# A change to a kernel

A Trainium2 kernel in raw Bass. Each change is traced through the code before it is run; then its result is given, and at the end why.

## The inputs

From the reference program:

~~~python
D_MODEL = 1024
BATCH = 1
SEQ = 512
DEPTH = 1
DEC_BATCH = 8
DEC_SEQ = 16
PAST_LEN = 512
CHUNK = 64
N_MEM = 256
EPS = 1e-6
GDN_HEADS = 4
GDN_DK = 128
GDN_DV = 128
GDN_CONV = 4
GDN_QK = GDN_HEADS * GDN_DK
GDN_V = GDN_HEADS * GDN_DV
GDN_CONV_DIM = 2 * GDN_QK + GDN_V
SC_DIM = 256
SC_GROUPS = 4
SC_CONV = 3
SB_HEADS = 4
SB_DH = 64
SB_W = SB_HEADS * SB_DH
SB_BLOCK = 128
D_MIX = GDN_V + SC_DIM + SB_W
IN_SIZES = (GDN_QK, GDN_QK, GDN_V, GDN_V, GDN_HEADS, GDN_HEADS,
            SC_DIM, SC_DIM, SC_DIM, SB_W, SB_W, SB_W)
D_IN = 2 * GDN_QK + 2 * GDN_V + 2 * GDN_HEADS + 3 * SC_DIM + 3 * SB_W
MEM_HEADS = 4
MEM_DH = 128
MEM_W = MEM_HEADS * MEM_DH
D_FF = 2816
FFN_CONV = 3
kernel_name = "hybrid_streaming_encoder_step"
F32 = jnp.float32
~~~

The reference program's inputs, by name, type and shape:

~~~text
x_prompt: float32 [1, 512, 1024]
x_sample: float32 [8, 16, 1024]
mem_prompt: float32 [1, 256, 1024]
state_gdn: float32 [1, 8, 4, 128, 128]
cache_gdn_conv: float32 [1, 8, 3, 1536]
cache_sc_conv: float32 [1, 8, 2, 256]
cache_sb_k: float32 [1, 8, 512, 4, 64]
cache_sb_v: float32 [1, 8, 512, 4, 64]
cache_mem_k: float32 [1, 8, 256, 4, 128]
cache_mem_v: float32 [1, 8, 256, 4, 128]
cache_ffn_conv: float32 [1, 8, 2, 2816]
norm_mix_g: float32 [1, 1024]
w_in: float32 [1, 1024, 3592]
gdn_conv_w: float32 [1, 4, 1536]
gdn_A_log: float32 [1, 4]
gdn_dt_bias: float32 [1, 4]
gdn_norm_g: float32 [1, 128]
sc_conv_w: float32 [1, 3, 256]
sc_norm_g: float32 [1, 256]
sb_norm_g: float32 [1, 256]
w_mix_out: float32 [1, 1024, 1024]
norm_mem_g: float32 [1, 1024]
mem_in_norm_g: float32 [1, 1024]
w_mq: float32 [1, 1024, 512]
w_mk: float32 [1, 1024, 512]
w_mv: float32 [1, 1024, 512]
mq_norm_g: float32 [1, 128]
mk_norm_g: float32 [1, 128]
w_mo: float32 [1, 512, 1024]
norm_ffn_g: float32 [1, 1024]
w_gate: float32 [1, 1024, 2816]
w_up: float32 [1, 1024, 2816]
ffn_conv_w: float32 [1, 3, 2816]
w_down: float32 [1, 2816, 1024]
~~~

## The kernel

This version passes the check below. Parts that the changes do not touch are left out, as marked.

~~~python
import concourse.bass as bass
from concourse import mybir
from contextlib import ExitStack
F32 = mybir.dt.float32
F32R = mybir.dt.float32r
ALU = mybir.AluOpType
ACT = mybir.ActivationFunctionType
AX = mybir.AxisListType
P = 128
D_MODEL, SEQ, DEC_BATCH, DEC_SEQ, PAST_LEN = 1024, 512, 8, 16, 512
KD = D_MODEL // P
TOK = SEQ + DEC_BATCH * DEC_SEQ
PT = SEQ // P
NT = TOK // P
HALF = TOK // 2
N_MEM, EPS = 256, 1e-6
HEADS, DK = 4, 128
GDN_DIM = 3 * HEADS * DK
SC_DIM, SB_W, SB_DH = 256, 256, 64
D_IN = 3592
D_FF = 2816
FT = D_FF // P
GAB = 2048
SCOL = GAB + 2 * HEADS
CKCOL = SCOL + 3 * SC_DIM + SB_W
PAD = 3
NEG = -1.0e30
RING = 6
BLK = 2048
LEVELS = 7
XIN = 4
SAMPLE_LEVELS = 4
LANE_SIZES = (("w8", 64), ("cacheT", 288), ("cacheS", 32), ("gmk", 128), ("gcw", 48), ("scw", 6), ("gout", 8), ("gmq", 1),
              ("dtb", 4), ("alog", 4))
LANE_AT = {}
LANES = 0
# ... lines 37 to 42 stand in the diff
R2 = R1 + 2 * KD * TOK * 4
R3 = R2 + 6 * BLK * 4
R5 = R3 + FT * TOK * 4
def hybrid_step(nc, A, O):
    ctx = ExitStack()
    with ctx:
        at_r5 = [R5]
        def at(name, shape, offset, dt=F32):
            return nc.alloc_sbuf_tensor_at(name, shape, dt, offset=offset)
        def keep(name, shape, dt=F32):
            n = 4
            for s in shape[1:]:
                n *= s
            t = at(name, shape, at_r5[0], dt)
            at_r5[0] += (n + 31) // 32 * 32
            return t
        def sem(name):
            return ctx.enter_context(nc.semaphore(name))
        def spread(ap, axis, shape):
            return ap.unsqueeze(axis).to_broadcast(shape)
        xres = at("xres", [P, NT, D_MODEL], R0)
        mhi = at("mhi", [P, KD, N_MEM], R0, F32R)
        mlo = at("mlo", [P, KD, N_MEM], R0 + KD * N_MEM * 4, F32R)
        scr = [at(f"scr{n}", [P, HEADS, P], R0 + 2048 * n) for n in range(10)]
        att_a = [at(f"att_a{n}", [P, 640], R0 + 7712 * n) for n in range(2)]
        att_m = [at(f"att_m{n}", [P, 648], R0 + 7712 * n + 2560) for n in range(2)]
        att_t = [at(f"att_t{n}", [P, 640], R0 + 7712 * n + 5152) for n in range(2)]
# ... lines 70 to 85 stand in the diff
        rG = [at(f"rG{n}", [P, TOK], R3 + (20 + n) * TOK * 4) for n in range(2)]
        mxhi = at("mxhi", [P, KD, TOK], R3 + 4 * TOK * 4, F32R)
        mxlo = at("mxlo", [P, KD, TOK], R1, F32R)
        sqA = [at(f"sqA{n}", [P, TOK], R0 + 2560 * n) for n in range(2)]
        rA = [at(f"rA{n}", [P, TOK], R0 + 5120 + 2560 * n) for n in range(2)]
        gT = at("gT", [8, TOK], R3 + 51200)
        sqM = [at(f"sqM{n}", [P, TOK], R3 + 30720 + 2560 * n) for n in range(2)]
        rM = [at(f"rM{n}", [P, TOK], R3 + 35840 + 2560 * n) for n in range(2)]
        wraw = [at(f"wraw{n}", [P, BLK], R2 + BLK * 4 * n) for n in range(2)]
        whi = [at(f"whi{n}", [P, BLK], R2 + BLK * 4 * (2 + n), F32R) for n in range(2)]
        wlo = [at(f"wlo{n}", [P, BLK], R2 + BLK * 4 * (4 + n), F32R) for n in range(2)]
        qkvz = at("qkvz", [P, 16, TOK], R3)
        cq = at("cq", [P, 2, TOK], R3 + 16 * TOK * 4)
        yb = at("yb", [P, 2, TOK], R3 + 18 * TOK * 4)
        kT = at("kT", [P, 2, TOK], R3 + 20 * TOK * 4)
        xin = [at(f"xin{n}", [P, D_MODEL], R3 + (0, 4096, 40960, 45056)[n]) for n in range(XIN)]
        xn = [at(f"xn{n}", [P, D_MODEL], R3 + 8192 + 4096 * n) for n in range(2)]
        junk = at("junk", [P, D_MODEL], R3 + 16384)
        gmix = at("gmix", [P, D_MODEL], R3 + 20480)
        gmin = at("gmin", [P, D_MODEL], R3 + 24576)
        qm = at("qm", [P, HEADS, TOK], R3)
        omhi = at("omhi", [P, HEADS, TOK], R3 + 10240, F32R)
        omlo = at("omlo", [P, HEADS, TOK], R3 + 20480, F32R)
        gmem = at("gmem", [P, D_MODEL], R3 + 30720)
        xn2 = [at(f"xn2{n}", [P, D_MODEL], R3 + 34816 + 4096 * n) for n in range(2)]
        junk2 = at("junk2", [P, D_MODEL], R3 + 43008)
        gffn = at("gffn", [P, D_MODEL], R3 + 47104)
        probs = [at(f"probs{n}", [P, HEADS, N_MEM], R3 + 30720 + 4096 * n) for n in range(2)]
        probT = [at(f"probT{n}", [P, HEADS, 2, P], R3 + 38912 + 4096 * n) for n in range(2)]
        stsb = at("stsb", [P, 2, HEADS, P], R3 + 51200)
        act = at("act", [P, FT, TOK], R3)
        ckv = keep("ckv", [P, NT, 512])
        smp_v, smp_kb, smp_kd, smp_w, smp_ws = [at(f"smp{n}", [P, HEADS, P], R5 + 2048 * n) for n in range(5)]
        yc = keep("yc", [P, 2, TOK])
        scC = at("scC", [P, 2, TOK], at_r5[0] - 2 * TOK * 4)
        mkout = at("mkout", [P, 2, 512], at_r5[0] - 2 * TOK * 4)
        memkT = keep("memkT", [P, HEADS, N_MEM])
# ... lines 123 to 137 left out
        w8hi = keep("w8hi", [P, KD, 8], F32R)
        w8lo = keep("w8lo", [P, KD, 8], F32R)
        lanes = keep("lanes", [P, LANES])
        epsc = keep("epsc", [P, 1])
        nA = keep("nA", [P, HEADS])
        def lane(name, *dims):
            c, n = LANE_AT[name]
            v = lanes[:, c:c + n]
            return v.rearrange("p (a b) -> p a b", b=dims[-1]) if len(dims) == 2 else v
        w8raw, cacheT, cacheS = lane("w8", KD, 8), lane("cacheT", 12, 24), lane("cacheS", 2, 16)
        gmk, gcw, scw = lane("gmk", DK), lane("gcw", 12, 4), lane("scw", 2, 3)
        gout, gmq, dtb, alog = lane("gout", 8), lane("gmq", 1), lane("dtb", HEADS), lane("alog", HEADS)
        stat = keep("stat", [P, 3, 40])
        mstat = keep("mstat", [P, 4, NT, HEADS])
        gba = keep("gba", [P, NT, 8])
        beta = keep("beta", [P, NT, HEADS])
        gdec = keep("gdec", [P, NT, HEADS])
        gtmp = keep("gtmp", [P, 4, NT, HEADS])
        gcs = keep("gcs", [P, NT, 3, HEADS])
        kdec = keep("kdec", [P, NT, HEADS])
        bege = keep("bege", [P, NT, HEADS])
        etot = keep("etot", [P, NT, HEADS])
        etotS = keep("etotS", [P, HEADS, DEC_BATCH])
        cst = keep("cst", [P, 12, 27])
        scst = keep("scst", [P, 2, 18])
        qbl = at("qbl", [P, 2, DEC_BATCH, 32], R0 + 15456)
        flanes = at("flanes", [P, FT * 19], R5)
        fcw = flanes[:, 0:FT * 3].rearrange("p (a b) -> p a b", b=3)
        cacheF = flanes[:, FT * 3:FT * 19].rearrange("p (a b) -> p a b", b=16)
        fcst = at("fcst", [P, FT, 18], R5 + 1696)
        assert at_r5[0] <= 229344, at_r5[0]
        bank = [ctx.enter_context(nc.psum_tensor(f"bank{b}", [P, 512], F32)) for b in range(8)]
        bank_full = [sem(f"bank_full{b}") for b in range(8)]
        bank_free = [sem(f"bank_free{b}") for b in range(8)]
        w_loaded = [sem(f"w_loaded{n}") for n in range(2)]
        s = {n: sem(n) for n in (
# ... lines 174 to 183 stand in the diff
            return t[:, :, :].rearrange("p a b -> p (a b)")
        def quad(b):
            return bank[b][:, :].rearrange("p (a b) -> p a b", a=4)
        def conv_s(t):
            return t[:, PAD + SEQ:PAD + SEQ + DEC_BATCH * (PAD + DEC_SEQ)].rearrange("p (b t) -> p b t", b=DEC_BATCH)
        def tri(i):
            return uptri if i < PT else up16
        def mixed(f):
            return qkvz[:, f, :] if f < 4 else yb[:, f - 4, :] if f < 6 else yc[:, f - 6, :]
        def dest1(n, mem, x):
            return mem[:, :, n * P:(n + 1) * P] if n < 2 else x[:, :, (n - 2) * P:(n - 1) * P]
        def at_banks(n):
            return 1 if SB_ITEMS[n][0] == "p" else 2
        turns = [0] * 8
        use = {}
        ring_at = [0, 0]
        ksteps = [0]
        ends = {}
        def filled(eng, key):
            b, n = use[key]
            eng.wait_ge(bank_full[b], n)
            return b
        def evacuated(eng, key):
            b, n = use[key]
            eng.wait_ge(bank_free[b], n)
        def passed(eng, key):
            kind, what = ends[key]
            if kind == "bank":
                filled(eng, what)
            else:
                eng.wait_ge(s["kstep"], what)
        blocks = []
        def cols(w, c0, n=256):
            blocks.append((w[:, c0:c0 + n].rearrange("(k p) c -> p k c", p=P), KD, n))
            return len(blocks) - 1
        def rows(w, k0, nk, c0):
            blocks.append((w[k0 * P:(k0 + nk) * P, c0:c0 + 512].rearrange("(k p) c -> p k c", p=P), nk, 512))
            return len(blocks) - 1
        B_MK = [rows(A["w_mk"], k, 4, 0) for k in (0, 4)]
        B_MV = [rows(A["w_mv"], k, 4, 0) for k in (0, 4)]
        B_CQ = cols(A["w_in"], SCOL + 3 * SC_DIM)
        B_CK = [rows(A["w_in"], k, 4, CKCOL) for k in (0, 4)]
        B_SB, B_SC, B_SX = [cols(A["w_in"], SCOL + SC_DIM * n) for n in range(3)]
        B_QKV = [cols(A["w_in"], 256 * n) for n in range(6)]
        B_Z = [cols(A["w_in"], 256 * n) for n in (6, 7)]
        B_OUT = [[rows(A["w_mix_out"], k, 4, 512 * h) for k in (4, 0)] for h in range(2)]
        B_MQ = [cols(A["w_mq"], 256 * n) for n in range(2)]
        B_MO = [[rows(A["w_mo"], 0, 4, 512 * h)] for h in range(2)]
        B_GU = [(cols(A["w_gate"], 256 * n), cols(A["w_up"], 256 * n)) for n in range(FT // 2)]
        B_DN = [[rows(A["w_down"], k, min(4, FT - k), 512 * h) for k in range(0, FT, 4)] for h in range(2)]
# ... lines 234 to 237 left out
        NI = 20
# ... lines 239 to 241 left out
        WOVEN = [(name, i, c) for name, i in [("sC", B_SC), ("sx", B_SX)] + [(("qkv", n), b) for n, b in enumerate(B_QKV)]
                 for c in range(2)]
        N_P = len(WOVEN)
# ... lines 245 to 247 left out
        def _(pe):
# ... lines 249 to 352 left out
            def scores(n):
                kind, x, i = SB_ITEMS[n]
                if kind == "p":
                    hp, h2 = divmod(x, 2)
# ... lines 357 to 359 left out
                    T.matmul(bank[b][:, 0:w], cq[r, hp, i * P:(i + 1) * P], kT[r, hp, 0:w], start=True, stop=False)
# ... lines 361 to 365 left out
                for b2 in range(2):
                    bt = 2 * x + b2
                    pe.wait_ge(s[f"kc_loaded{bt}"], 16)
                    for hp in range(2):
                        g = 2 * b2 + hp
                        r = slice(32 * g, 32 * g + 32)
                        last = T.matmul(bank[zo][r, :], qbl[:, hp, bt, :], kTs[bt][:, hp, :], start=True, stop=True)
                        if g == 3:
                            done(last, ("z", n, 0))
                        last = T.matmul(bank[zn][r, 0:P], qbl[:, hp, bt, :], kT[:, hp, SEQ:TOK], start=True, stop=True)
                        if g == 3:
                            done(last, ("z", n, 1))
            def turn_probs(n):
                kind, x, i = SB_ITEMS[n]
                pe.wait_ge(s["A_ready"], n + 1)
                nb = i + 1 if kind == "p" else 5
                lo = 640 - nb * P
                for g in range((nb + 3) // 4):
                    b = take(("AT", n, g))
                    for j in range(4 * g, min(nb, 4 * g + 4)):
                        ins = T.transpose(bank[b][:, (j % 4) * P:(j % 4 + 1) * P],
                                          att_a[n % 2][:, lo + j * P:lo + (j + 1) * P], ident[:, :])
                    done(ins, ("AT", n, g))
            oc = {}
            def values(n):
                kind, x, i = SB_ITEMS[n]
                for g in range(1 if kind == "p" else 2):
                    evacuated(pe, ("AT", n, g))
                a = att_t[n % 2]
                if kind == "p":
                    hp, h2 = divmod(x, 2)
                    if h2 == 0 and i == 0:
                        oc[hp] = take(("oc", hp), long=True)
                    for j in range(i + 1):
                        ins = T.matmul(bank[oc[hp]][64 * h2:64 * h2 + 64, i * P:(i + 1) * P],
                                       ckv[:, j, 256 + 64 * x:320 + 64 * x], a[:, j * P:(j + 1) * P],
                                       start=(j == 0), stop=(j == i))
                    if h2 == 1 and i == PT - 1:
                        done(ins, ("oc", hp))
                        ends[("av", n)] = ("bank", ("oc", hp))
                    else:
                        step(ins, ("av", n))
                    return
                if x == 0:
# ... lines 410 to 421 stand in the diff
                if x == 3 and b2 == 1:
                    done(ins, ("oc", 2))
                    ends[("av", n)] = ("bank", ("oc", 2))
                elif b2 == 1:
                    step(ins, ("av", n))
            pe.wait_ge(s["ident_ready"], 1)
            def turn1(n):
                turn_rows("norm1", n, xn[n % 2], n + 1)
            def mleft(h, k):
                return mhi[:, k, :], mlo[:, k, :]
            turn1(0)
            turn1(1)
            for n in range(2):
                for g in range(2):
                    evacuated(pe, ("norm1", n, g))
            down("mk", 0, B_MK, mleft, 2, behind=lambda i: turn1(2 + i))
            down("mv", 0, B_MV, mleft, 2, behind=lambda i: turn1(2 + i))
            turn1(6)
            for t in range(2):
                evacuated(pe, ("mk", 0, t))
                b = take(("memkT", t))
                for h in range(HEADS):
                    ins = T.transpose(bank[b][:, h * P:(h + 1) * P], mkout[:, t, h * P:(h + 1) * P], ident[:, :])
                done(ins, ("memkT", t))
            for n in range(2, 2 + NT):
                for g in range(2):
                    evacuated(pe, ("norm1", n, g))
            across(("cq", 0), B_CQ, hhi, hlo)
            pe.wait_ge(s["w8_ready"], 2)
            for h in range(2):
                b = take(("gates", h))
                hs = slice(h * HALF, (h + 1) * HALF)
                for k in range(KD):
                    T.matmul(bank[b][0:8, 0:HALF], w8hi[:, k, :], hhi[:, k, hs], start=(k == 0), stop=False)
                    T.matmul(bank[b][0:8, 0:HALF], w8hi[:, k, :], hlo[:, k, hs], start=False, stop=False)
                    ins = T.matmul(bank[b][0:8, 0:HALF], w8lo[:, k, :], hhi[:, k, hs], start=False, stop=(k == KD - 1))
# ... lines 458 to 468 left out
            for hp in range(2):
                for g, ts in enumerate(((0, 1, 2, 3), (4,))):
                    b = take(("kT", hp, g))
                    for j, t in enumerate(ts):
                        ins = T.transpose(bank[b][:, j * P:(j + 1) * P], ckv[:, t, hp * P:(hp + 1) * P], ident[:, :])
                    done(ins, ("kT", hp, g))
            pe.wait_ge(s["consts"], 1)
            for n, (name, i, c) in enumerate(WOVEN):
                across(name, i, hhi, hlo, (c,))
                if n == 0:
                    for hp in range(2):
                        for g in range(2):
                            evacuated(pe, ("kT", hp, g))
# ... lines 482 to 493 left out
            for j in range(4):
                across(("z", j // 2), B_Z[j // 2], hhi, hlo, (j % 2,))
                if j == 0:
                    turn_probs(N_P - 1)
                    values(N_P - 2)
                elif j == 1:
                    values(N_P - 1)
# ... lines 501 to 505 left out
            scores(N_P)
            for n in range(N_P, NI + 1):
                if n + 1 < NI:
                    scores(n + 1)
                if n < NI:
                    turn_probs(n)
                if n >= N_P + 1:
# ... lines 513 to 545 left out
            for i in range(NT):
                pe.wait_ge(s["xt0_ready"], i + 1)
# ... lines 548 to 555 left out
            for l in range(1, LEVELS):
                if l == LEVELS - 1:
                    turn_vk(PT)
                for i in TILES_AT[l]:
                    pe.wait_ge(s["lm_ready"], LM_ORDER.index((l, i)) + 1)
                    evacuated(pe, ("X", l - 1, i))
                    b = take(("Y", l, i))
                    for h in range(HEADS):
                        ins = T.matmul(bank[b][:, h * P:(h + 1) * P], scr[4 + LM_ORDER.index((l, i)) % 2][:, h, :],
# ... lines 565 to 579 left out
            def w_part(i):
                evacuated(pe, ("dX", (LEVELS if i < PT else SAMPLE_LEVELS) - 1, i))
                pe.wait_ge(s["kd_ready"], 1 if i == PT else i + 2)
# ... lines 583 to 701 left out
            def mem_scores(i):
                for g in range(2):
                    b = take(("ms", i, g))
                    for j in range(2):
                        h = 2 * g + j
                        ins = T.matmul(bank[b][:, j * N_MEM:(j + 1) * N_MEM], qm[:, h, i * P:(i + 1) * P], memkT[:, h, :],
                                       start=True, stop=True)
                    done(ins, ("ms", i, g))
            def mem_probs(i):
                pe.wait_ge(s["prob_ready"], i + 1)
# ... lines 712 to 727 left out
            sT = [take(("sT", nb), long=True) for nb in range(2)]
            def sample_scores(bt):
                pe.wait_ge(s[f"mc_loaded{bt}"], 16)
                for nb in range(2):
                    for h in range(HEADS):
                        c0 = h * P + DEC_SEQ * bt
                        ins = T.matmul(bank[sT[nb]][:, c0:c0 + DEC_SEQ], kmT[bt][:, h, nb * P:(nb + 1) * P],
                                       qm[:, h, SEQ + DEC_SEQ * bt:SEQ + DEC_SEQ * (bt + 1)], start=True, stop=True)
                    if bt == DEC_BATCH - 1:
                        done(ins, ("sT", nb))
                if bt < DEC_BATCH - 1:
                    step(ins, ("sT", bt))
                else:
                    ends[("sT", bt)] = ("bank", ("sT", 1))
            mem_scores(0)
            for i in range(PT):
                if i + 1 < PT:
                    mem_scores(i + 1)
                sample_scores(2 * i)
                mem_probs(i)
                sample_scores(2 * i + 1)
                if i >= 1:
                    mem_values(i - 1)
            mem_values(PT - 1)
            for nb in range(2):
                evacuated(pe, ("sT", nb))
            for g in range(2):
                b = take(("ms", PT, g))
                for j in range(2):
                    for nb in range(2):
                        ins = T.transpose(bank[b][:, (2 * j + nb) * P:(2 * j + nb + 1) * P], stsb[:, nb, 2 * g + j, :],
                                          ident[:, :])
                done(ins, ("ms", PT, g))
            def mem_out(n):
                evacuated(pe, ("om", n))
                for half in range(2):
                    rows_tile("mo", half, B_MO[half], lambda h, k: (omhi[:, k, :], omlo[:, k, :]), n)
            def turn_norm3(n):
                turn_rows("norm3", n, xn3[n % 2], 2 + 2 * NT + n + 1)
            mem_out(0)
            mem_out(1)
            mem_probs(PT)
            for g in range(2):
# ... lines 771 to 777 stand in the diff
                        ins = T.matmul(bank[b][:, c0:c0 + DEC_SEQ], mkraw[bt][:, nb, h * P:(h + 1) * P],
                                       probT[PT % 2][:, h, nb, DEC_SEQ * bt:DEC_SEQ * (bt + 1)],
                                       start=(nb == 0), stop=(nb == 1))
                if bt == DEC_BATCH - 1:
                    done(ins, ("om", PT))
                n, kk = 2 + bt // 4, bt % 4
                if kk == 0:
                    evacuated(pe, ("om", n))
                for half in range(2):
                    b2 = take(("mo", half, n)) if kk == 0 else use[("mo", half, n)][0]
                    wh, wl = wv(whi, B_MO[half][0]), wv(wlo, B_MO[half][0])
                    tt = slice(n * P, (n + 1) * P)
                    T.matmul(bank[b2][:, :], omhi[:, kk, tt], wh[:, kk, :], start=(kk == 0), stop=False)
                    T.matmul(bank[b2][:, :], omhi[:, kk, tt], wl[:, kk, :], start=False, stop=False)
                    last = T.matmul(bank[b2][:, :], omlo[:, kk, tt], wh[:, kk, :], start=False, stop=(kk == 3))
                    if kk == 3:
                        done(last, ("mo", half, n))
            turn_norm3(0)
            turn_norm3(1)
            turn_norm3(2)
            mem_out(4)
            turn_norm3(3)
            for n in range(3):
                for g in range(2):
                    evacuated(pe, ("norm3", n, g))
            across_half(("gate", 0), B_GU[0][0], 0)
            turn_norm3(4)
            across_half(("up", 0), B_GU[0][1], 0)
            for n in range(3, NT):
                for g in range(2):
                    evacuated(pe, ("norm3", n, g))
            across_half(("gate", 0), B_GU[0][0], 1)
            across_half(("up", 0), B_GU[0][1], 1)
            for j in range(1, FT // 2):
                across(("gate", j), B_GU[j][0], hhi, hlo)
                across(("up", j), B_GU[j][1], hhi, hlo)
            def ready_a(h, k):
                pe.wait_ge(s["alo_ready"], FT * h + k + 1)
            def left_a(h, k):
                n = (FT * h + k) % KD
                return hhi[:, n, :], hlo[:, n, :]
            down("dn", 0, B_DN[0], left_a, NT, ready_a)
            down("dn", 1, B_DN[1], left_a, NT, ready_a)
        @block.sync
        def _(sp):
            D = sp.dma_start
            def load_w(i):
                if i >= 2:
                    sp.wait_ge(s["w_lo_ready"], i - 1)
                D(wv(wraw, i), blocks[i][0]).then_inc(w_loaded[i % 2], 16)
            def load_rows(n):
                if n >= XIN:
                    sp.wait_ge(s["xn_ready"], n - XIN + 1)
                src = A["mem_prompt"][n * P:(n + 1) * P, :] if n < 2 else \
                    A["x_prompt"][(n - 2) * P:(n - 1) * P, :] if n < 2 + PT else A["x_sample"]
                D(xin[n % XIN][:, :], src).then_inc(s[f"x_loaded{n % XIN}"], 16)
            load_w(0)
            load_rows(0)
            D(gmin[:, :], A["mem_in_norm_g"].partition_broadcast(P)).then_inc(s["gmin_loaded"], 16)
            load_rows(1)
            load_rows(2)
            D(gmix[:, :], A["norm_mix_g"].partition_broadcast(P)).then_inc(s["gmix_loaded"], 16)
            load_w(1)
            load_rows(3)
            load_rows(4)
            load_w(2)
# ... lines 844 to 849 stand in the diff
                    for t in range(2):
                        evacuated(sp, ("mk", 0, t))
                    D(O["p_mem_k"].rearrange("(t p) c -> p t c", p=P), mkout[:, :, :]).then_inc(s["out_mk"], 16)
                    for t in range(2):
                        evacuated(sp, ("mv", 0, t))
                    D(O["p_mem_v"].rearrange("(t p) c -> p t c", p=P), memv[:, :, :]).then_inc(s["out_mv"], 16)
                if i == B_QKV[1]:
                    for t in range(NT):
                        evacuated(sp, ("ck", 0, t))
                    for col, name in ((0, "sb_k"), (256, "sb_v")):
# ... lines 860 to 893 stand in the diff
                D(stS[:, bt, :, :], A["state_gdn"][bt].rearrange("h k v -> k h v")).then_inc(s["st_loaded"], 16)
            for i in B_OUT[1]:
                load_w(i)
            evacuated(sp, ("dS", PT - 1))
            D(O["p_gdn_state"].rearrange("h k v -> k h v"), stP[(PT - 1) % 2][:, :, :]).then_inc(s["out_pstate"], 16)
            for h in range(HEADS):
                for g in range(2):
                    evacuated(sp, ("dSs", h, g))
            for bt in range(DEC_BATCH):
                D(O["s_gdn_state"][bt].rearrange("h k v -> k h v"), stS[:, bt, :, :]).then_inc(s["out_sstate"], 16)
            sp.wait_ge(s["ylo_ready"], 8)
            D(xres[:, 0:PT, :], A["x_prompt"].rearrange("(t p) c -> p t c", p=P)).then_inc(s["xres_loaded"], 16)
# ... lines 906 to 921 stand in the diff
            D(O["ffn_conv"], fcst[:, :, :]).then_inc(s["out_frows"], 16)
            for i in range(B_DN[0][0] + 2, NB):
                load_w(i)
            for half in range(2):
                for t in range(NT):
                    evacuated(sp, ("dn", half, t))
                    c = slice(512 * half, 512 * half + 512)
                    dst = O["y_prompt"][t * P:(t + 1) * P, c] if t < PT else O["y_sample"][:, c]
                    D(dst, xres[:, t, c]).then_inc(s["out_y"], 16)
            for name, n in (("out_sb", 4), ("out_mk", 1), ("out_mv", 1), ("out_rows", 2), ("out_frows", 1),
                            ("out_pstate", 1), ("out_sstate", DEC_BATCH), ("out_y", 2 * NT)):
                sp.wait_ge(s[name], 16 * n)
        @block.gpsimd
        def _(pool):
            G = nc.gpsimd
            chain = [0]
            def link(ins):
                chain[0] += 1
                ins.then_inc(s["pool_chain"], 1)
                pool.wait_ge(s["pool_chain"], chain[0])
            sel = G.affine_select
            G.memset(epsc[:, :], EPS).then_inc(s["eps_ready"], 1)
            link(G.memset(ident[:, :], 0.0))
            sel(out=ident[:, :], in_=ident[:, :], compare_op=ALU.not_equal, fill=1.0, base=0, pattern=[[-1, P]],
                channel_multiplier=1).then_inc(s["ident_ready"], 1)
            def cut_lo(i):
                pool.wait_ge(s["w_hi_ready"], i + 1)
                G.tensor_tensor(wv(wlo, i), wv(wraw, i), wv(whi, i).bitcast(F32), ALU.subtract)\
                    .then_inc(s["w_lo_ready"], 1)
            for i in range(4):
                cut_lo(i)
            pool.wait_ge(s["w8_ready"], 1)
            G.tensor_tensor(w8lo[:, :, :], w8raw[:, :, :], w8hi[:, :, :].bitcast(F32), ALU.subtract)\
                .then_inc(s["w8_ready"], 1)
            cut_lo(4)
            cut_lo(5)
            for t, v in ((ones, 1.0), (negm, NEG), (newm, 0.0), (own8, 1.0), (same16, 1.0)):
# ... lines 959 to 998 left out
            def decays(i):
                pool.wait_ge(s["dt_ready"], i + 1)
                if i >= 2:
                    pool.wait_ge(s["lt_ready"], i - 1)
# ... lines 1003 to 1005 left out
            for i in range(NT):
# ... lines 1007 to 1010 left out
                G.tensor_tensor(XT[:, i, :, :], spread(ident[:, :], 1, [P, HEADS, P]), XT[:, i, :, :], ALU.subtract)\
                    .then_inc(s["xt0_ready"], 1)
            for n, (l, i) in enumerate(LM_ORDER):
                if n >= 2:
                    filled(pool, ("Y",) + LM_ORDER[n - 2])
                G.tensor_tensor(scr[4 + n % 2][:, :, :], LT[:, i, :, :], spread(lmask[:, l, :], 1, [P, HEADS, P]),
                                ALU.mult).then_inc(s["lm_ready"], 1)
# ... lines 1018 to 1034 left out
        def _(act_e):
# ... lines 1036 to 1042 left out
            def cut_hi(i):
                e.wait_ge(w_loaded[i % 2], 16 * (i // 2 + 1))
                if i >= 2:
                    passed(e, i - 2)
# ... lines 1047 to 1133 left out
            def sb_turned(n):
                if n >= 2:
                    passed(e, ("av", n - 2))
# ... lines 1137 to 1157 left out
            for hp in range(2):
                for g, (c0, w) in enumerate(((0, SEQ), (SEQ, P))):
                    b = filled(e, ("kT", hp, g))
                    V(kT[:, hp, c0:c0 + w], bank[b][:, 0:w], ACT.Copy).then_inc(bank_free[b], 1)
            def to_yc(hp):
                b = filled(e, ("oc", hp))
                V(yc[:, hp, 0:SEQ], bank[b][:, :], ACT.Copy).then_inc(bank_free[b], 1)
# ... lines 1165 to 1186 left out
            for j in range(4):
# ... lines 1188 to 1190 left out
                if j == 0:
                    sb_turned(N_P - 1)
# ... lines 1193 to 1210 left out
            sb_in(N_P)
            for n in range(N_P, NI):
                if n + 1 < NI:
# ... lines 1214 to 1228 left out
            filled(e, ("z", NI - 1, 1))
# ... lines 1230 to 1232 left out
            for h2 in range(2):
                r = slice(64 * h2, 64 * h2 + 64)
                for hp in range(2):
                    src = bank[b][r, 256 * hp:256 * hp + 256].rearrange("p (b q t) -> p b q t", b=DEC_BATCH, q=2)[:, :, h2, :]
                    ins = V(yc[r, hp, SEQ:TOK].rearrange("p (b t) -> p b t", b=DEC_BATCH), src, ACT.Copy)
            ins.then_inc(bank_free[b], 1)
            for i in range(NT):
# ... lines 1240 to 1244 left out
                if i >= 2:
                    e.wait_ge(s["lt_ready"], i - 1)
# ... lines 1247 to 1344 left out
            def soft(i):
                e.wait_ge(s["max_ready"], i + 1)
                if i >= 2:
                    filled(e, ("pT", i - 2, 1))
                for h in range(HEADS):
                    b = filled(e, ("ms", i, h // 2)) if h % 2 == 0 else b
                    ins = V(probs[i % 2][:, h, :], bank[b][:, (h % 2) * N_MEM:(h % 2 + 1) * N_MEM], ACT.Exp,
# ... lines 1352 to 1361 left out
            def om_part(i):
                b = filled(e, ("om", i))
                V(omhi[:, :, i * P:(i + 1) * P], quad(b), ACT.Copy).then_inc(s["om_hi"], 1)
# ... lines 1365 to 1372 left out
            b = filled(e, ("sT", 0))
# ... lines 1374 to 1388 left out
            for j in range(FT // 2):
                for c in range(2):
                    ct = 2 * j + c
                    if ct >= 2:
                        e.wait_ge(s["ffn_conv"], ct - 1)
# ... lines 1394 to 1402 left out
                for c in range(2):
                    ct = 2 * j + c
                    e.wait_ge(s["ffn_conv"], ct + 1)
                    V(act[:, ct, :], act[:, ct, :], ACT.Silu).then_inc(s["ffn_silu"], 1)
                cut_hi(29 + 2 * j)
            nxt = B_DN[0][0] + 2
            for n in range(2 * FT):
                half, k = divmod(n, FT)
                if n >= KD:
                    passed(e, ("dn",) + divmod(n - KD, FT))
# ... lines 1413 to 1416 left out
                V(hhi[:, n % KD, :], act[:, k, :], ACT.Copy).then_inc(s["ahi_ready"], 1)
# ... lines 1418 to 1424 left out
        def _(dve):
# ... lines 1426 to 1525 left out
            def square(c):
                if c < 2:
                    passed(dve, ("av", N_P - 1))
# ... lines 1529 to 1603 left out
            for n in range(N_P, NI):
                weights(n)
            passed(dve, ("av", NI - 1))
# ... lines 1607 to 1619 left out
            for i in range(NT):
# ... lines 1621 to 1640 left out
                V.tensor_tensor(qkvz[:, 0:HEADS, tt], qkvz[:, 0:HEADS, tt], er[:, :, :], ALU.mult).then_inc(s["lt_ready"], 1)
            def vk_part(i):
# ... lines 1643 to 1649 left out
                V.tensor_tensor(slots[1][:, :, :], quad(b), spread(bege[:, i, :], 2, [P, HEADS, P]), ALU.mult)\
                    .then_inc(s["kd_ready"], 1)
# ... lines 1652 to 1751 left out
            def soft_max(i):
# ... lines 1753 to 1757 left out
                V.tensor_scalar(mstat[:, 1, i, :], mstat[:, 0, i, :], -mscale, None, ALU.mult).then_inc(s["max_ready"], 1)
            def soft_norm(i):
# ... lines 1760 to 1764 left out
                ins.then_inc(s["prob_ready"], 1)
            def om_part(i):
                dve.wait_ge(s["om_hi"], i + 1)
# ... lines 1768 to 1779 left out
            b = filled(dve, ("sT", 1))
# ... lines 1781 to 1807 left out
            for j in range(FT // 2):
                for c in range(2):
# ... lines 1810 to 1814 left out
                    conv(t, act[:, ct, :], fcw[:, ct, :], 3, fcst[:, ct, :], 2).then_inc(s["ffn_conv"], 1)
                for c in range(2):
                    ct = 2 * j + c
                    dve.wait_ge(s["ffn_silu"], ct + 1)
# ... lines 1819 to 1822 left out
            def act_lo(n):
                half, k = divmod(n, FT)
                dve.wait_ge(s["ahi_ready"], n + 1)
# ... lines 1826 to 1831 left out
            for n in range(FT + 4, 2 * FT):
                act_lo(n)
            for n in range(NT):
                add_res("dn", 1, n)
_INS = ["x_prompt", "x_sample", "mem_prompt", "state_gdn", "cache_sb_v", "cache_mem_v", "norm_mix_g", "w_in", "w_mix_out",
        "norm_mem_g", "mem_in_norm_g", "w_mq", "w_mk", "w_mv", "w_mo", "norm_ffn_g", "w_gate", "w_up", "w_down"]
_SHAPES = {"x_prompt": (512, 1024), "x_sample": (128, 1024), "mem_prompt": (256, 1024), "state_gdn": (8, 4, 128, 128),
           "cache_sb_v": (8, 512, 256), "cache_mem_v": (8, 256, 512)}
_OUTS = [("y_prompt", (512, 1024), (1, 512, 1024)), ("y_sample", (128, 1024), (8, 16, 1024)),
         ("p_gdn_state", (4, 128, 128), (1, 1, 4, 128, 128)), ("gdn_conv", (128, 12, 27), None),
         ("sc_conv", (128, 2, 18), None), ("p_sb_k", (512, 256), (1, 1, 512, 4, 64)),
         ("p_sb_v", (512, 256), (1, 1, 512, 4, 64)), ("p_mem_k", (256, 512), (1, 1, 256, 4, 128)),
         ("p_mem_v", (256, 512), (1, 1, 256, 4, 128)), ("ffn_conv", (128, 22, 18), None),
         ("s_gdn_state", (8, 4, 128, 128), (1, 8, 4, 128, 128)),
         ("s_sb_k", (128, 256), (1, 8, 16, 4, 64)), ("s_sb_v", (128, 256), (1, 8, 16, 4, 64))]
def _layout(np, inputs):
    def by_lane(a, rows):
        return a.reshape(rows, -1, 128).transpose(2, 1, 0).reshape(128, -1)
    def every_lane(a):
        return np.broadcast_to(a.reshape(1, -1), (128, a.size))
    i = {k: np.asarray(v) for k, v in inputs.items()}
    w8 = i["w_in"][0][:, GAB:GAB + 8].reshape(KD, 128, 8).transpose(1, 0, 2).reshape(128, -1)
    parts = {"w8": w8, "cacheT": by_lane(i["cache_gdn_conv"], 24), "cacheS": by_lane(i["cache_sc_conv"], 16),
             "gmk": every_lane(i["mk_norm_g"]), "gcw": by_lane(i["gdn_conv_w"], 4), "scw": by_lane(i["sc_conv_w"], 3),
             "gout": np.concatenate([np.repeat(i["gdn_norm_g"].reshape(128, 1), 4, axis=1), by_lane(i["sc_norm_g"], 1),
                                     by_lane(i["sb_norm_g"], 1)], axis=1),
             "gmq": i["mq_norm_g"].reshape(128, 1), "dtb": every_lane(i["gdn_dt_bias"]), "alog": every_lane(i["gdn_A_log"])}
    return {"lanes": np.concatenate([parts[n] for n, _ in LANE_SIZES], axis=1),
            "flanes": np.concatenate([by_lane(i["ffn_conv_w"], 3), by_lane(i["cache_ffn_conv"], 16)], axis=1),
            "cache_sb_k": i["cache_sb_k"][0].reshape(8, 512, 2, 128).transpose(0, 3, 2, 1),
            "cache_mem_k": i["cache_mem_k"][0].reshape(8, 256, 4, 128).transpose(0, 3, 2, 1)}
def _rows(a, first):
    r = a.transpose(2, 1, 0).reshape(a.shape[2], -1)
    n = r.shape[1]
    return r[0:first].reshape(1, 1, first, n), r[first:].reshape(1, 8, first, n)
def kernel(**inputs):
# ... lines 1868 to 1874 stand in the diff
    for name, a in given.items():
        arrays[f"in_{name}"] = _np.ascontiguousarray(a)
        A[name] = nc.dram_tensor(f"in_{name}", a.shape, F32, kind="ExternalInput").ap()
    for name, shape, _ in _OUTS:
        O[name] = nc.dram_tensor(f"out_{name}", shape, F32, kind="ExternalOutput").ap()
    hybrid_step(nc, A, O)
    got = _run(nc, [arrays], core_ids=[0]).results[0]
    o = {name: got[f"out_{name}"].reshape(shape or s) for name, s, shape in _OUTS}
    for name, first in (("gdn_conv", 3), ("sc_conv", 2), ("ffn_conv", 2)):
        o["p_" + name], o["s_" + name] = _rows(o[name], first)
    return tuple(o[name] for name in ("y_prompt", "y_sample", "p_gdn_state", "p_gdn_conv", "p_sc_conv", "p_sb_k", "p_sb_v",
                                      "p_mem_k", "p_mem_v", "p_ffn_conv", "s_gdn_state", "s_gdn_conv", "s_sc_conv",
                                      "s_sb_k", "s_sb_v", "s_ffn_conv"))
~~~

## The check

Each version is built for the chip and then run in the instruction-level simulator with its race detector on. The run must end, and the outputs must be finite and agree with the reference within bounds. A version can fail by a data race, a semaphore race, a deadlock, NaN or inf, wrong values, a read of memory that it has not written, or a refusal by the build. The simulator fills memory that was never written with NaN and refuses most reads of bytes that still belong to an earlier tile.

## Change 1, to the kernel above

~~~diff
--- before.py
+++ after.py
@@ -37,6 +37,8 @@
 for _name, _n in LANE_SIZES:
     LANE_AT[_name] = (LANES, _n)
     LANES += _n
+SCRATCH = 1024
+EARLY = 1152
 ARENA = 16512
 R0 = ARENA
 R1 = R0 + NT * D_MODEL * 4
@@ -70,16 +72,18 @@
         hhi = at("hhi", [P, KD, TOK], R1, F32R)
         hlo = at("hlo", [P, KD, TOK], R1 + KD * TOK * 4, F32R)
         junk_mk = at("junk_mk", [P, HEADS, P], R3 + 51200 + TOK * 4)
-        kTs = [at(f"kTs{n}", [P, 2, 512], (R2 if n < 4 else R1) + 4096 * (n % 4)) for n in range(DEC_BATCH)]
-        vraw = [at(f"vraw{n}", [P, 4, 256], R1 + 16384 + 4096 * n) for n in range(4)]
+        kTs = [at(f"kTs{n}", [P, 2, 512], R2 + 4096 * n if n < 4 else EARLY + 4096 * (n - 4) if n < 7 else R1)
+               for n in range(DEC_BATCH)]
+        vraw = [at(f"vraw{n}", [P, 4, 256], R1 + 4096 * (n + 1)) for n in range(DEC_BATCH)]
         XT = at("XT", [P, NT, HEADS, P], R1)
         qkD = at("qkD", [P, NT, HEADS, P], R1 + 10240)
         LT = at("LT", [P, NT, HEADS, P], R1 + 20480)
         XY = at("XY", [P, NT, HEADS, P], R1 + 30720)
         stS = at("stS", [P, DEC_BATCH, HEADS, P], R1 + 20480)
         stP = [at(f"stP{n}", [P, HEADS, P], R1 + 20480 + 16384 + 2048 * n) for n in range(2)]
-        mkraw = [at(f"mkraw{n}", [P, 2, 512], R1 + 4096 * n) for n in range(DEC_BATCH)]
-        kmT = [at(f"kmT{n}", [P, HEADS, N_MEM], R1 + 4096 * n) for n in range(DEC_BATCH)]
+        mkraw = [at(f"mkraw{n}", [P, 2, 512], R1 + 12288 + 4096 * n if n < 7 else EARLY) for n in range(DEC_BATCH)]
+        kmT = [at(f"kmT{n}", [P, HEADS, N_MEM], EARLY + 4096 * n if n < 3 else R5 + 3328 + 4096 * (n - 3) if n < 5
+                  else R1 + 4096 * (n - 5)) for n in range(DEC_BATCH)]
         vmask = [at(f"vmask{n}", [P, DEC_BATCH, P], R0 + 4096 * n) for n in range(2)]
         rsrc = [[at(f"rsrc{n}{m}", [P, HEADS, P], R3 + (16, 20)[n] * TOK * 4 + 2048 * m) for m in range(2)] for n in range(2)]
         sqG = [at(f"sqG{n}", [P, TOK], R3 + (16 + n) * TOK * 4) for n in range(2)]
@@ -174,10 +178,11 @@
             "eps_ready", "ident_ready", "consts", "small_loaded", "gmin_loaded", "gmix_loaded", *[f"x_loaded{n}" for n in range(XIN)], "rstd_ready", "xn_ready", "h_hi_ready",
             "w_hi_ready", "w_lo_ready", "w8_ready", "kstep", "conv_done", "sig_ready", "silu_done", "sq_ready", "rinv_ready",
             "l2_done", "gates", "gates_act", "rhs_ready", "dif_ready", "dt_ready", "dtu_ready", "small_exp",
-            "lt_ready", "xt0_ready", "lm_ready", "kd_ready", "vc_loaded0", "vc_loaded1", "vc_loaded2", "vc_loaded3",
+            "lt_ready", "xt0_ready", "lm_ready", "kd_ready", *[f"vc_loaded{n}" for n in range(DEC_BATCH)],
             *[f"kc_loaded{n}" for n in range(DEC_BATCH)], "A_ready", "q_blocks", "st_loaded", "vm_ready", "sqf_ready", "rf_ready", "y_ready",
             "yhi_ready", "ylo_ready", "xres_loaded", "gm_loaded", "f_loaded", "qsq_ready", "qr_ready", "qm_ready",
-            "max_ready", "prob_ready", *[f"mc_loaded{n}" for n in range(DEC_BATCH)], "om_hi", "ffn_conv", "ffn_silu", "ahi_ready",
+            "max_ready", "prob_ready", *[f"mc_loaded{n}" for n in range(DEC_BATCH)],
+            *[f"mv_loaded{n}" for n in range(DEC_BATCH)], "om_hi", "ffn_conv", "ffn_silu", "ahi_ready",
             "alo_ready", "out_sb", "out_mk", "out_mv", "out_rows", "out_frows", "out_pstate", "out_sstate",
             "out_y", "dve_chain", "act_chain", "pool_chain")}
         def flat(t):
@@ -410,12 +415,12 @@
                     oc[2] = take(("oc", 2), long=True)
                 for b2 in range(2):
                     bt = 2 * x + b2
-                    pe.wait_ge(s[f"vc_loaded{bt % 4}"], 16 * (bt // 4 + 1))
+                    pe.wait_ge(s[f"vc_loaded{bt}"], 16)
                     for hp in range(2):
                         g = 2 * b2 + hp
                         c0 = (hp * DEC_BATCH + bt) * 32
                         for j in range(5):
-                            v = vraw[bt % 4][:, j, hp * P:(hp + 1) * P] if j < 4 \
+                            v = vraw[bt][:, j, hp * P:(hp + 1) * P] if j < 4 \
                                 else ckv[:, PT, 256 + hp * P:256 + (hp + 1) * P]
                             ins = T.matmul(bank[oc[2]][:, c0:c0 + 32], v, a[:, j * P + 32 * g:j * P + 32 * g + 32],
                                            start=(j == 0), stop=(j == 4))
@@ -771,7 +776,7 @@
                 evacuated(pe, ("pT", PT, g))
             b = take(("om", PT))
             for bt in range(DEC_BATCH):
-                pe.wait_ge(s[f"mc_loaded{bt}"], 32)
+                pe.wait_ge(s[f"mv_loaded{bt}"], 16)
                 for h in range(HEADS):
                     for nb in range(2):
                         c0 = h * P + DEC_SEQ * bt
@@ -844,6 +849,10 @@
             D(lanes[:, :], A["lanes"]).then_inc(s["small_loaded"], 16)
             load_rows(5)
             load_rows(6)
+            def load_mem_k(bt):
+                D(kmT[bt][:, :, :], A["cache_mem_k"][bt]).then_inc(s[f"mc_loaded{bt}"], 16)
+            def load_k(bt):
+                D(kTs[bt][:, :, :], A["cache_sb_k"][bt]).then_inc(s[f"kc_loaded{bt}"], 16)
             for i in range(3, B_OUT[0][0]):
                 load_w(i)
                 if i == B_CK[0]:
@@ -860,34 +869,27 @@
                         D(O["p_" + name].rearrange("(t p) c -> p t c", p=P), ckv[:, 0:PT, col:col + 256])\
                             .then_inc(s["out_sb"], 16)
                         D(O["s_" + name], ckv[:, PT, col:col + 256]).then_inc(s["out_sb"], 16)
-            def load_k(bt):
-                D(kTs[bt][:, :, :], A["cache_sb_k"][bt])\
-                    .then_inc(s[f"kc_loaded{bt}"], 16)
-            def load_v(bt):
-                D(vraw[bt % 4][:, :, :], A["cache_sb_v"][bt].rearrange("(j p) c -> p j c", p=P))\
-                    .then_inc(s[f"vc_loaded{bt % 4}"], 16)
+                if i in B_QKV[2:5]:
+                    load_k(4 + B_QKV.index(i) - 2)
             for bt in range(4):
                 sp.wait_ge(s["w_lo_ready"], B_Z[bt // 2] + 1)
                 load_k(bt)
             for c in range(2):
                 for h in range(2):
                     filled(sp, (("z", 1), c, h))
-            for bt in range(4, DEC_BATCH):
-                load_k(bt)
-            load_v(0)
-            load_v(1)
-            load_v(2)
-            load_v(3)
+            for bt in range(DEC_BATCH):
+                D(vraw[bt][:, :, :], A["cache_sb_v"][bt].rearrange("(j p) c -> p j c", p=P)).then_inc(s[f"vc_loaded{bt}"], 16)
+                if bt == 3:
+                    load_k(7)
             sp.wait_ge(s["conv_done"], 14)
             D(O["gdn_conv"], cst[:, :, :]).then_inc(s["out_rows"], 16)
             D(O["sc_conv"], scst[:, :, :]).then_inc(s["out_rows"], 16)
             for n in range(2):
                 filled(sp, ("z", N_P + n, 1))
                 load_w(B_OUT[0][n])
-            for x in (0, 1):
-                passed(sp, ("av", N_P + x))
-                for b2 in range(2):
-                    load_v(4 + 2 * x + b2)
+            filled(sp, ("z", NI - 1, 1))
+            for bt in range(3):
+                load_mem_k(bt)
             evacuated(sp, ("dX", LEVELS - 1, PT - 1))
             evacuated(sp, ("dX", SAMPLE_LEVELS - 1, PT))
             for bt in range(DEC_BATCH):
@@ -906,16 +908,19 @@
             D(xres[:, PT, :], A["x_sample"]).then_inc(s["xres_loaded"], 16)
             D(gmem[:, :], A["norm_mem_g"].partition_broadcast(P)).then_inc(s["gm_loaded"], 16)
             D(flanes[:, :], A["flanes"]).then_inc(s["f_loaded"], 16)
+            for bt in (3, 4):
+                load_mem_k(bt)
             for i in range(B_OUT[1][1] + 1, B_GU[0][0]):
                 load_w(i)
             D(gffn[:, :], A["norm_ffn_g"].partition_broadcast(P)).then_inc(s["gm_loaded"], 16)
             filled(sp, (("mq", 1), 1, 1))
+            for bt in (5, 6, 7):
+                load_mem_k(bt)
             for bt in range(DEC_BATCH):
-                D(kmT[bt][:, :, :], A["cache_mem_k"][bt]).then_inc(s[f"mc_loaded{bt}"], 16)
-            for bt in range(DEC_BATCH):
-                passed(sp, ("sT", bt))
+                if bt == 7:
+                    passed(sp, ("sT", 0))
                 D(mkraw[bt][:, :, :], A["cache_mem_v"][bt].rearrange("(j p) c -> p j c", p=P))\
-                    .then_inc(s[f"mc_loaded{bt}"], 16)
+                    .then_inc(s[f"mv_loaded{bt}"], 16)
             for i in range(B_GU[0][0], B_DN[0][0] + 2):
                 load_w(i)
             sp.wait_ge(s["ffn_conv"], FT)
@@ -1868,7 +1873,7 @@
     import numpy as _np
     import concourse.bacc as _bacc
     from concourse.bass_utils import run_bass_kernel_spmd as _run
-    nc = _bacc.Bacc("TRN2", target_bir_lowering=False, num_devices=1)
+    nc = _bacc.Bacc("TRN2", target_bir_lowering=False, num_devices=1, dynamic_dma_scratch_size=SCRATCH)
     arrays, A, O = {}, {}, {}
     given = {name: inputs[name].reshape(_SHAPES.get(name, inputs[name].shape[1:])) for name in _INS}
     given.update(_layout(_np, inputs))
~~~

### Trace

1. Hunks in order.
   - Constants: SCRATCH = 1024 and EARLY = 1152 are added.
   - Buffers: kTs4..6 move to EARLY and kTs7 to R1. vraw becomes eight buffers from R1+4096. mkraw0..6 go to R1+12288 and up, mkraw7 to EARLY. kmT0..2 go to EARLY, kmT3 and kmT4 to R5+3328 and up, kmT5..7 to R1.
   - Semaphores: vc_loaded0..7 replace four, and mv_loaded0..7 are new.
   - PE waits: vc_loaded{bt} at 16 and mv_loaded{bt} at 16.
   - SP queue: load_k(4..6) move into the weight loop. All vraw loads come at once, with load_k(7) after vraw3. The av waits go and a z(NI-1,1) wait comes. load_mem_k is split 0..2, 3..4, 5..7. Only mkraw7 waits on ("sT",0).
   - Build: dynamic_dma_scratch_size = SCRATCH.

2. Addresses. R0 = 16512, R1 = 36992, R2 = 77952, R3 = 127104, R5 = 183424. R1 spans 40960 bytes. EARLY runs 1152..13440 for three 4096-byte tiles, below R0. The old ARENA is 16384+128 and the new EARLY is 1024+128, so the same 128 bytes above the scratch stay free. Each tile is 2·512·4, 4·256·4 or 4·256·4 = 4096 bytes, matching its stride.

3. Is a 1 KiB scratch enough? The Trainium skill, on DMA, ties the SBUF descriptor rings to DMAs issued from GpSimd; SP DMAs are generated in hardware without that ring. Every printed `dma_start` is on `nc.sync` or in the `block.sync` body. Pool lines 959 to 998 and 1018 to 1034 are left out, and no printed semaphore belongs to a pool load. The printed lines show no user of the scratch.

4. Semaphore count. bank_full, bank_free and w_loaded give 18. The dictionary holds 99 with vc 8, kc 8, mc 8 and mv 8. The total of 117 is below the 256 on the core, of which some are reserved.

5. kTs4..6. `if i in B_QKV[2:5]: load_k(4 + B_QKV.index(i) - 2)` gives blocks 12, 13, 14 and loads 4, 5, 6. The bytes have no earlier user in printed code, so no wait is owed. PE waits `s[f"kc_loaded{bt}"], 16` before reading each. The function is defined before the loop.

6. kTs0..3 are unchanged, in wraw0 and wraw1. They are loaded after w_lo_ready reaches 17 and 18. B_OUT[0] blocks 18 and 19 overwrite them after z(16,1) and z(17,1), which end the reads of bt 0,1 and of bt 2,3.

7. kTs7 and vraw. kTs7 occupies R1..R1+4096, vraw0 R1+4096..8192 and vraw7 R1+32768..36864. They are disjoint and inside hhi/hlo. SP first waits for all four banks of ("z",1), the last projection on hhi and hlo. PE matmuls complete in program order, so the new reach into hlo, 32768..36864, is dead too. The larger range closes on the same four waits.

8. vraw reads. `pe.wait_ge(s[f"vc_loaded{bt}"], 16)` meets one increment of 16 per semaphore. With bt = 0, 4 and 7 the index `vraw[bt]` follows the load's index. No slot is reused, so dropping `passed(sp, ("av", N_P + x))` releases nothing that still needs protection.

9. Could XT, LT or XY be written before the new vraw reads end? XT now covers vraw0, vraw1 and part of kTs7's area, where it once covered kTs. DVE has `passed(dve, ("av", NI - 1))` before its tile loop, and Pool's XT update follows `dt_ready`. ACT has `filled(e, ("z", NI - 1, 1))`, which alone would be too weak for vraw. ACT then copies oc 2 into yc before its NT loop, and its freeing of that bank implies the fill; lines 1230 to 1232 are left out. XT operands depend on LT from DVE, so the chain passes av NI-1.

10. kmT0..2 overwrite kTs4..6 at EARLY. SP runs `filled(sp, ("z", NI - 1, 1))` first. For x = 3 the last matmul into zn carries done, and it follows every scores matmul, those with kTs4..6 included. Does this wait block anything needed by it? kc_loaded0..7, vc_loaded0..7 and B_OUT[0] loads are issued ahead of it. It cannot close a cycle in the printed queue.

11. kmT3 and kmT4 lie at R5+3328..7424 and R5+7424..11520.
   - flanes takes 22·19·4 = 1672 bytes. fcst runs 1696..3280. Neither overlaps.
   - smp1..smp4 and ckv lie underneath up to 10240. smp tiles cover all of ckv, so ckv's readers precede them.
   - yc starts at 10240, and kmT4 covers its first 1280 bytes. Is yc still read? `mixed(f)` returns yc for f = 6, 7. SP has waited `s["ylo_ready"], 8`, one for each of the eight mixed columns, before these loads.
   - smp tiles feed the sample GDN. SP has waited for evacuation of every `("dSs", h, g)`, and the eight y columns consume the GDN output.

12. Later writers under kmT3 and kmT4. xn3 is defined in left-out lines. Even if it lay there, its first row needs the mo product, and PE issues `mem_out(0)` after all eight sample_scores. That order protects the bytes wherever xn3 stands.

13. kmT5..7 take R1..12288 and mkraw0..6 take R1+12288..40960, disjoint. The wait `filled(sp, (("mq", 1), 1, 1))` is on the last mq group. It covers hlo to its end, including the newly used 32768..40960. mkraw0..6 no longer overlie any kmT, so removing their sT waits is matched by the layout.

14. mkraw7 overlies kmT0 exactly (EARLY..EARLY+4096). `passed(sp, ("sT", 0))` waits on kstep, and step is attached to sample_scores(0)'s last matmul, after both nb. kmT1 and kmT2 are not touched. sample_scores(0) needs mc_loaded0, qm and mo-free banks. MO weights 24 and 25 were issued before, so the SP wait does not hold up its own condition.

15. Value reads. `mv_loaded{bt}` reaches 16 once, and mc_loaded now only reaches 16, matched by sample_scores. norm3's writes to hhi and hlo follow PE transposes issued after the last mkraw matmul, so R1 is not rewritten early.

16. Forecast. Each relocated buffer has a wait covering its old occupant. The riskiest access is kmT4 over the head of yc, closed by `sp.wait_ge(s["ylo_ready"], 8)`. Residual risk is the reduced scratch's real base and unseen users of R1 or R5. The version is expected to pass.

Verdict before the run: it passes the check (chance of passing: 84 in 100).

### Result

The version passed the check. It also gave the right result on a Trainium2 chip.

## Why change 1 passed

A near version failed with a semaphore race:

~~~text
SemaphoreRace: PE (I-3854) waits for semaphore $190 mc_loaded5 >= 16, which can be met by SP (I-7324) (incremented it to 16) and also by SP (I-7332) (incremented it to 32): on hardware the wait may pass after either.
~~~

From that version to this one:

~~~diff
--- before.py
+++ after.py
@@ -182,5 +182,6 @@
             *[f"kc_loaded{n}" for n in range(DEC_BATCH)], "A_ready", "q_blocks", "st_loaded", "vm_ready", "sqf_ready", "rf_ready", "y_ready",
             "yhi_ready", "ylo_ready", "xres_loaded", "gm_loaded", "f_loaded", "qsq_ready", "qr_ready", "qm_ready",
-            "max_ready", "prob_ready", *[f"mc_loaded{n}" for n in range(DEC_BATCH)], "om_hi", "ffn_conv", "ffn_silu", "ahi_ready",
+            "max_ready", "prob_ready", *[f"mc_loaded{n}" for n in range(DEC_BATCH)],
+            *[f"mv_loaded{n}" for n in range(DEC_BATCH)], "om_hi", "ffn_conv", "ffn_silu", "ahi_ready",
             "alo_ready", "out_sb", "out_mk", "out_mv", "out_rows", "out_frows", "out_pstate", "out_sstate",
             "out_y", "dve_chain", "act_chain", "pool_chain")}
@@ -776,5 +777,5 @@
             b = take(("om", PT))
             for bt in range(DEC_BATCH):
-                pe.wait_ge(s[f"mc_loaded{bt}"], 32)
+                pe.wait_ge(s[f"mv_loaded{bt}"], 16)
                 for h in range(HEADS):
                     for nb in range(2):
@@ -920,5 +921,5 @@
                     passed(sp, ("sT", 0))
                 D(mkraw[bt][:, :, :], A["cache_mem_v"][bt].rearrange("(j p) c -> p j c", p=P))\
-                    .then_inc(s[f"mc_loaded{bt}"], 16)
+                    .then_inc(s[f"mv_loaded{bt}"], 16)
             for i in range(B_GU[0][0], B_DN[0][0] + 2):
                 load_w(i)
~~~

The easiest place to break is the sample memory cache. The old kernel put both loads of one `bt` on `mc_loaded{bt}`, and `passed(sp, ("sT", bt))` held each value load until PE had passed its key wait of 16. The new layout gives mkraw0 to mkraw6 bytes that no kmT holds, so those waits go, and only mkraw7, which lies over kmT0, keeps `passed(sp, ("sT", 0))`.

The value load can then be issued before PE's wait. The near version still incremented `mc_loaded{bt}` in both. Its message names PE's wait `mc_loaded5 >= 16`, met by I-7324 (to 16) and I-7332 (to 32); by the code these are likely the kmT5 and mkraw5 loads. Here mkraw increments `mv_loaded{bt}` and PE waits for it at 16, so each of these semaphores has one DMA and one meaning. The rule comes from the message. The Trainium skill, on DMA semaphores, adds that up to 16 engines finish independently, so two transfers in flight can fill one count before the first has landed. The near version would risk stale kmT reads on a chip; not run.

Bytes are closed by `filled(sp, (("mq", 1), 1, 1))` for R1 and `sp.wait_ge(s["ylo_ready"], 8)` for kmT3 and kmT4.

The trace in hindsight. The forecast was right. Step 15 decided it, with one increment on each `mv_loaded{bt}` and `mc_loaded{bt}`; steps 13 and 14 closed the bytes. Step 13 judged the removed sT waits by layout alone and did not say that they also kept the two increments apart.

Step 9 is false in "vraw0, vraw1 and part of kTs7's area": XT is 10240 bytes from R1, so it covers all of kTs7 (0 to 4096), all of vraw0 (4096 to 8192) and only the first 2048 bytes of vraw1.

Steps 3, 9 and 12 leaned on left-out lines. The simulator and chip passes settle that the 1024-byte scratch served this kernel.

To carry over. When a relayout removes the wait between two DMA loads, check their semaphores as well as their bytes: if both increment one semaphore and the consumer waits for the first count, the removed wait was also ordering the second increment. Give the second load its own semaphore, unless its increment is ordered after the consumer's wait or after the increments that the wait counts.
